# A change to a kernel

A Trainium2 kernel in Tile for eight cores. Each change is traced through the code before it is run; then its result is given, and at the end why.

## The inputs

From the reference program:

~~~python
D_MODEL = 1024
BATCH = 1
SEQ = 512
DEPTH = 1
D_MIX = D_MODEL
D_CONV = D_MIX // 2
D_ATTN = D_MIX - D_CONV
CONV_WIDTH = 3
CONV_GROUPS = 8
HEAD_DIM = 64
V_DIM = 2 * HEAD_DIM
N_HEADS = D_ATTN // V_DIM
Q_WIDTH = N_HEADS * 2 * HEAD_DIM
D_IN = 3 * D_CONV + 2 * Q_WIDTH + N_HEADS * V_DIM
Q_BLOCK = 128
N_EXPERT_GROUPS = 4
EXPERTS_PER_GROUP = 8
TOP_K = 2
D_EXPERT = D_MODEL // 2
EPS = 1e-6
kernel_name = "hymba_conv_diffattn_hmoe_layer"
_drawn_inputs = setup_float32
def setup_float32(seed: int = 0) -> dict:
    key = jax.random.key(0)
    ks = jax.random.split(key, 20)
    f32 = jnp.float32
    G, E, F = N_EXPERT_GROUPS, EXPERTS_PER_GROUP, D_EXPERT
    def nrm(k, shape, scale):
        return jax.random.normal(k, shape, f32) * scale
    return {
        "x": nrm(ks[0], (BATCH, SEQ, D_MODEL), 1.0),
        "attn_norm_g": 1.0 + nrm(ks[1], (DEPTH, D_MODEL), 0.02),
        "w_in": nrm(ks[2], (DEPTH, D_MODEL, D_IN), D_MODEL ** -0.5),
        "conv_w": nrm(ks[3], (DEPTH, CONV_WIDTH, D_CONV), CONV_WIDTH ** -0.5),
        "conv_out_g": 1.0 + nrm(ks[4], (DEPTH, D_CONV), 0.02),
        "q_norm_g": 1.0 + nrm(ks[5], (DEPTH, HEAD_DIM), 0.02),
        "k_norm_g": 1.0 + nrm(ks[6], (DEPTH, HEAD_DIM), 0.02),
        "lambda_q1": nrm(ks[7], (DEPTH, HEAD_DIM), 0.1),
        "lambda_k1": nrm(ks[8], (DEPTH, HEAD_DIM), 0.1),
        "lambda_q2": nrm(ks[9], (DEPTH, HEAD_DIM), 0.1),
        "lambda_k2": nrm(ks[10], (DEPTH, HEAD_DIM), 0.1),
        "attn_subln_g": 1.0 + nrm(ks[11], (DEPTH, V_DIM), 0.02),
        "w_out": nrm(ks[12], (DEPTH, D_MIX, D_MODEL), D_MIX ** -0.5),
        "ffn_norm_g": 1.0 + nrm(ks[13], (DEPTH, D_MODEL), 0.02),
        "w_router_group": nrm(ks[14], (DEPTH, D_MODEL, G), D_MODEL ** -0.5),
        "w_router_expert": nrm(ks[15], (DEPTH, D_MODEL, G * E), D_MODEL ** -0.5),
        "w_exp_gate": nrm(ks[16], (DEPTH, G, E, D_MODEL, F), D_MODEL ** -0.5),
        "w_exp_up": nrm(ks[17], (DEPTH, G, E, D_MODEL, F), D_MODEL ** -0.5),
        "w_exp_down": nrm(ks[18], (DEPTH, G, E, F, D_MODEL), F ** -0.5),
    }
def setup_float32(seed=0):
    import zlib
    import numpy as np
    out = dict(_drawn_inputs(seed))
    spreads = {}
    factors = {'conv_out_g': 9.578,
     'q_norm_g': 2.965,
     'k_norm_g': 3.057,
     'lambda_q2': 4.067,
     'lambda_k2': 6.71,
     'attn_subln_g': 11.789,
     'lambda_q1': 8.0,
     'lambda_k1': 8.0,
     'ffn_norm_g': 5.679}
    for name, (base, spread) in spreads.items():
        noise = np.random.default_rng([zlib.crc32(name.encode()), seed]).standard_normal(out[name].shape)
        drawn = base * np.exp(spread * noise) if base else spread * noise
        out[name] = __import__('jax').numpy.asarray(drawn.astype(out[name].dtype))
    for name, factor in factors.items():
        out[name] = (out[name] * factor).astype(out[name].dtype)
    return out
def setup_inputs():
    return {k: jnp.asarray(v).astype(jnp.bfloat16) for k, v in setup_float32(0).items()}
~~~

## The kernel

This version passes the check below. Parts that the changes do not touch are left out, as marked.

~~~python
import numpy as np
import ml_dtypes
import concourse.bass as bass
from concourse.replica_groups import get_cc_xor_peer_info
from concourse import mybir
F32 = mybir.dt.float32
BF = mybir.dt.bfloat16
AF = mybir.ActivationFunctionType
OP = mybir.AluOpType
AX = mybir.AxisListType
G = [list(range(8))]
EPS = 1e-6
CAP = 64
ORD = [0, 2, 1, 3]
# ... lines 15 to 36 left out
def kernel(tc, ins, outs):
    nc = tc.nc
    V, A, PE, PO, SP = nc.vector, nc.scalar, nc.tensor, nc.gpsimd, nc.sync
# ... lines 40 to 45 left out
    wd = ins["w_exp_down"][0, 0]
    ctab = nc.inline_tensor(_consts(), name="ctab")
    ttab = nc.inline_tensor(_thr(), name="ttab")
    pid = SP.partition_id()
# ... lines 50 to 54 left out
    with ExitStack() as es:
        P = es.enter_context(tc.sbuf_pool(name="main", bufs=1))
        ew = es.enter_context(tc.sbuf_pool(name="ew", bufs=1))
        att_cm = tc.sbuf_pool(name="att", bufs=1)
        S = att_cm.__enter__()
# ... lines 60 to 68 left out
        A.dma_start(out=idt[:], in_=ctab[:, 0:128])
        A.dma_start(out=va[:], in_=ins["attn_norm_g"][0].rearrange("(k p) -> k p", p=128))
        for t in range(4):
            SP.dma_start(out=xs[:, t, :], in_=x[t * 128:(t + 1) * 128, :])
        for kk in range(0, 8, 4):
            for j in range(3):
                SP.dma_start(out=W[:, kk:kk + 4, 128 * j:128 * j + 128], in_=wv[:, kk:kk + 4, bass.ds(1536 + 512 * j + head * 128, 128)])
        for j in range(3):
            SP.dma_start(out=W[:, :, 384 + 64 * j:448 + 64 * j], in_=wv[:, :, bass.ds(512 * j + pid * 64, 64)])
        cst = P.tile([128, 736], BF, name="cst")
        woC = P.tile([128, 4, 1024], BF, name="woC")
        def ldC(c):
            SP.dma_start(out=woC[:, c, :], in_=w_out[0:512, :].rearrange("(r c q) d -> c r q d", c=4, q=16)[c])
        woA = P.tile([128, 4, 1024], BF, name="woA")
        def ldA(i):
            SP.dma_start(out=woA[:, 2 * i:2 * i + 2], in_=w_out[512 + 256 * i:768 + 256 * i, :].rearrange("(h p) d -> p h d", p=128))
        ldC(0)
        vb_ = S.tile([10, 128], BF, name="vb_")
        SP.dma_start(out=vb_[0:8, :], in_=ins["ffn_norm_g"][0].rearrange("(k p) -> k p", p=128))
        for i, nme in enumerate(("q_norm_g", "k_norm_g")):
            SP.dma_start(out=vb_[8 + i:9 + i, :].rearrange("p (j d) -> p j d", j=2), in_=ins[nme][0:1, :].unsqueeze(1).broadcast_to((1, 2, 64)))
        ldC(1)
        vec2 = S.tile([4, 2, 64], BF, name="vec2")
        SP.dma_start(out=vec2[0:3], in_=ins["conv_w"][0, :, bass.ds(pid * 64, 64)].unsqueeze(1).broadcast_to((3, 2, 64)))
        SP.dma_start(out=vec2[3:4], in_=ins["conv_out_g"][:, bass.ds(pid * 64, 64)].unsqueeze(1).broadcast_to((1, 2, 64)))
        thr = P.tile([128, 2], F32, name="thr")
        SP.dma_start(out=thr[:], in_=ttab[bass.ds(pid, 1)].rearrange("o p c -> (o p) c"))
        ldC(2)
        ldC(3)
        ldA(0)
        lq = S.tile([128, 4, 64], BF, name="lq")
        for j, n in enumerate(["lambda_q1", "lambda_k1", "lambda_q2", "lambda_k2"]):
            SP.dma_start(out=lq[:, j, :], in_=ins[n][0:1, :].broadcast_to((128, 64)))
        gs = P.tile([128, 128], BF, name="gs")
# ... lines 103 to 117 stand in the diff
        Wu = [WU[:, e] for e in range(4)]
        def ldw(i, halves=(0, 1)):
            e = i // 2
            t_, s_ = ((Wg, wg), (Wu, wu))[i % 2]
            for f in halves:
                SP.dma_start(out=t_[e][:, 4 * f:4 * f + 4, :], in_=s_[e].rearrange("(k p) f -> p k f", p=128)[:, 4 * f:4 * f + 4, :])
        def gate(i, src, f=0):
            e = i // 2
            PO.tensor_copy((Wg, Wu)[i % 2][e][0:1, 4 * f, 0:1], src)
        identb = idt[:]
        ut = cst[:, 0:128]
        onesb = cst[:, 128:256]
        identf = P.tile([128, 128], F32, name="identf")
        PO.tensor_copy(identf[:], idt[:])
        o64 = S.tile([128, 128], F32, name="o64")
        PO.memset(o64[:], 0.0)
        PO.memset(o64[0:64, 0:64], 1.0 / 64)
        PO.memset(o64[64:128, 64:128], 1.0 / 64)
        epst = P.tile([128, 1], F32, name="epst")
        PO.memset(epst[:], EPS)
        uT = S.tile([128, 258], F32, name="uT")
        PO.memset(uT[0:64, 0:2], 0.0)
        kq = S.tile([128, 128], F32, name="kq")
        PO.iota(kq[:], pattern=[[1, 128]], base=0, channel_multiplier=-1, allow_small_or_imprecise_dtypes=True)
# ... lines 142 to 148 stand in the diff
        kO = S.tile([128, 256], F32, name="kO")
        vO = S.tile([128, 256], F32, name="vO")
        kP = P.tile([128, 256], F32, name="kP")
        vP = P.tile([128, 256], F32, name="vP")
        rA = P.tile([128, 2, 8, 32], BF, name="rA")
        rC = P.tile([128, 4, 128], BF, name="rC")
        mA = P.tile([128, 2, 8, 2, 16], BF, name="mA")
        mC = P.tile([64, 8, 2, 4, 16], BF, name="mC")
        gf = P.tile([128, 10], F32, name="gf")
        gwr = P.tile([128, 4, 2, 36], F32, name="gwr")
        ps_cm = tc.psum_pool(name="ps1", bufs=1)
        Q = ps_cm.__enter__()
        if True:
            def bank(tag, bufs=1, dt=F32, n=512):
                return Q.tile([128, n], dt, name=tag, tag=tag, bufs=bufs)
            def warm(n, dst):
                for i in range(n):
                    PE.matmul(dst, z[:, 0:128], z[:], start=True, stop=True)
            dum = bank("sps", bufs=2)
            warm(4, dum[:])
            PE.matmul(dum[:], z[:, bass.ds(pb * 128, 128)], z[:], start=True, stop=True)
            vp = Q.tile([128, 8], BF, name="vp", tag="tp", bufs=2)
# ... lines 171 to 175 left out
            xT = S.tile([128, 8, 512], BF, name="xT")
            xh = S.tile([128, 8, 512], BF, name="xh")
            xl = S.tile([128, 8, 512], BF, name="xl")
            for t in range(4):
                tp = Q.tile([128, 8, 128], BF, name="tp", tag="tp", bufs=2) if t < 2 else Q.tile([128, 8, 128], BF, name="tp", tag=("cps", "bps")[t - 2], bufs=1)
                for k in range(8):
# ... lines 182 to 190 stand in the diff
                if k % 3 == 2:
                    A.activation(xh[:, k, :], xT[:, k, :], AF.Identity, scale=gT[:, k:k + 1])
                else:
                    V.tensor_scalar(xh[:, k, :], xT[:, k, :], gT[:, k:k + 1], None, op0=OP.mult)
            for t in range(4):
                A.activation(junk[:], xs[:, t, :], AF.Square, scale=1.0 / 32, accum_out=sx[:, t:t + 1])
            rx = S.tile([128, 4], F32, name="rx")
            rstd(rx[:], sx[:], 1.0)
            for k in range(8):
                V.scalar_tensor_tensor(xl[:, k, :], xT[:, k, :], gT[:, k:k + 1], xh[:, k, :], op0=OP.mult, op1=OP.subtract)
            ex = S.tile([128, 4], F32, name="ex")
            V.tensor_scalar(ex[:], sx[:], EPS, EPS, op0=OP.add, op1=OP.mult)
            exq = S.tile([128, 2, 1], F32, name="exq")
            V.tensor_copy(exq[:], ex[:].rearrange("p (t b) -> p t b", b=2)[:, :, bass.ds(vb, 1)])
            rxq = S.tile([128, 2, 1], F32, name="rxq")
            V.tensor_copy(rxq[:], rx[:].rearrange("p (t b) -> p t b", b=2)[:, :, bass.ds(vb, 1)])
            rx2 = S.tile([128, 4], F32, name="rx2")
            V.tensor_tensor(rx2[:], rx[:], rx[:], OP.mult)
            qkv = [bank("qkv0"), bank("qkv1")]
            def projq(xx, first, last, ks=range(8)):
                for k in ks:
                    for t in range(2):
                        PE.matmul(qkv[t][:, 0:384], xx[:, k, bass.ds(pb * 128 + 256 * t, 128)], W[:, k, 0:384], start=(first and k == 0), stop=(last and k == 7))
            cps = bank("cps")
            bps = bank("bps")
            cdst = (cps[:, 0:256], bps[:, 0:256], cps[:, 256:512])
            def convp(j, xx, first, last):
                c0 = 384 + 64 * j
                for k in range(8):
                    for h in range(2):
                        PE.matmul(cdst[j][64 * h:64 * h + 64, :], W[:, k, c0:c0 + 64], xx[:, k, 256 * h:256 * h + 256],
                                  start=(first and k == 0), stop=(last and k == 7), skip_group_check=True)
            projq(xh, True, False)
            projq(xl, False, True, range(6))
            vp2 = Q.tile([128, 10], BF, name="vp2", tag="tp", bufs=2)
            PE.transpose(vp2[:], vb_[:], idt[0:10, 0:10])
            V.tensor_copy(gf[:], vp2[:])
            vp3 = Q.tile([128, 4], BF, name="vp3", tag="tp", bufs=2)
# ... lines 229 to 232 left out
            V.scalar_tensor_tensor(gqk[:], gf[:, 8:9], 0.125, gf[:, 9:10], op0=OP.mult, op1=OP.mult)
            projq(xl, False, True, range(6, 8))
            convp(0, xh, True, False)
            convp(0, xl, False, True)
            lp = S.tile([128, 2, 64], F32, name="lp")
            lqv = lq[:].rearrange("p (j i) d -> p i j d", i=2)
            bm = S.tile([128, 2, 4, 64], F32, name="bm")
            PO.tensor_copy(bm[:, 0], rx2[:].unsqueeze(2).broadcast_to((128, 4, 64)))
            PO.tensor_copy(bm[:, 1], ex[:].unsqueeze(2).broadcast_to((128, 4, 64)))
            for j in range(2):
                PO.tensor_scalar(mask[:, 256 + 128 * j:384 + 128 * j], kq[:], thr[:, j:j + 1], -1e30, op0=OP.is_gt, op1=OP.mult)
# ... lines 244 to 251 stand in the diff
            for t in range(2):
                A.activation(sq[:, t], qkv[t][:, 0:256], AF.Square, scale=0.125)
                V.tensor_reduce(ss[:, t], sq[:, t].rearrange("p (c d) -> p c d", c=4), AX.X, OP.add)
            for t in range(2):
                A.activation(ss[:, t], ss[:, t], AF.Ln, bias=exq[:, t])
            A.activation(ss[:], ss[:], AF.Exp, scale=-0.5)
            for t in range(2):
                V.tensor_scalar(vO[:, 128 * t:128 * t + 128], qkv[t][:, 256:384], rxq[:, t], None, op0=OP.mult)
            def normed(c0):
                for t in range(2):
                    V.tensor_tensor(kn[:, t, 64 * c0:64 * c0 + 128].rearrange("p (c d) -> p c d", d=64), qkv[t][:, 64 * c0:64 * c0 + 128].rearrange("p (c d) -> p c d", d=64),
                                    ss[:, t, c0:c0 + 2].unsqueeze(2).broadcast_to((128, 2, 64)), OP.mult)
            normed(2)
            normed(0)
            tk = Q.tile([128, 256], F32, name="tpk", tag="tp", bufs=2)
            for t in range(2):
                PE.transpose(tk[:, 128 * t:128 * t + 128], kn[:, t, 128:256], identf[:])
            u0 = S.tile([128, 256], F32, name="u0")
            A.copy(u0[:], cps[:, 0:256])
            A.activation(kO[:], tk[:], AF.Identity, scale=gqk[:])
            tq = Q.tile([128, 256], F32, name="tpq", tag="tp", bufs=2)
            for t in range(2):
                PE.transpose(tq[:, 128 * t:128 * t + 128], kn[:, t, 0:128], identf[:])
            qT = S.tile([128, 256], F32, name="qT")
            V.tensor_copy(qT[:], tq[:])
            c1_cm = tc.collective(replica_groups=G, shared_outs=[kP[:], vP[:], rC[:], rA[:]], sems=4)
            cc = c1_cm.__enter__()
            for arm in tc.SwitchCoreId([ET.Pool], n=128):
                pi = get_cc_xor_peer_info(arm.logical, 1, node_id_4=arm.node_id_4)
                for d_, s_, sm in ((kP, kO, cc.sems[0]), (vP, vO, cc.sems[1])):
                    cc.remote_dma(d_[:], s_[:], remote_sem=sm, pid=pi.peer_pid, routing_id=pi.peer_routing_id, dma_engine_mask=pi.peer_dma_mask)
# ... lines 283 to 292 stand in the diff
            A.activation(ls[:], ls[:], AF.Exp)
            nlam = S.tile([128, 1], F32, name="nlam")
# ... lines 295 to 300 stand in the diff
            offs = [(0, 256), (256, 512)]
            sps = {}
            def score(t, c, who):
                if who == 0:
                    sps[t, c] = bank("sps", bufs=2) if t == 0 else bank("tp", bufs=2)
                for b in range(t + 1):
                    PE.matmul(sps[t, c][:, 256 * b + 128 * who:256 * b + 128 * who + 128], qT[64 * c:64 * c + 64, 128 * t:128 * t + 128],
                              (kO, kP)[who][64 * c:64 * c + 64, 128 * b:128 * b + 128], start=True, stop=True, skip_group_check=True)
            def smax(t, c):
                o, n = offs[t]
                j = 2 * t + c
                V.tensor_tensor_reduce(ps_[:, c, o:o + n], sps[t, c][:, 0:n], mask[:, 512 - n:512], scale=-1.0, scalar=3e38, op0=OP.add, op1=OP.min, accum_out=nm[:, j:j + 1])
                A.activation(ps_[:, c, o:o + n], ps_[:, c, o:o + n], AF.Exp, bias=nm[:, j:j + 1], scale=-1.0, accum_out=l[:, j:j + 1])
            el = S.tile([128, 2], F32, name="el")
            def mkdg(t):
                rl = S.tile([128, 1], F32, name="rl%d" % t)
                V.reciprocal(rl[:], l[:, 2 * t + 1:2 * t + 2])
                V.scalar_tensor_tensor(rl[:], rl[:], nlam[:], l[:, 2 * t:2 * t + 1], op0=OP.mult, op1=OP.mult)
                o, n = offs[t]
                V.scalar_tensor_tensor(ps_[:, 0, o:o + n], ps_[:, 1, o:o + n], rl[:], ps_[:, 0, o:o + n], op0=OP.mult, op1=OP.add)
                V.scalar_tensor_tensor(el[:, t:t + 1], l[:, 2 * t:2 * t + 1], EPS, l[:, 2 * t:2 * t + 1], op0=OP.mult, op1=OP.mult)
            rb = bps[:, 256:512]
            for h in range(2):
# ... lines 324 to 336 stand in the diff
            smax(0, 0)
            smax(0, 1)
            smax(1, 0)
            smax(1, 1)
            V.tensor_tensor(uT[:, 2:258], u0[:], cps[:, 256:512], OP.mult)
# ... lines 342 to 346 left out
            V.scalar_tensor_tensor(y[:], uT[:, 1:257], vT2[:, 1:2], y[:], op0=OP.mult, op1=OP.add)
            V.scalar_tensor_tensor(y[:], uT[:, 0:256], vT2[:, 0:1], y[:], op0=OP.mult, op1=OP.add)
            V.tensor_tensor(y[:], y[:], bps[:, 0:256], OP.mult)
            ysq = S.tile([128, 256], F32, name="ysq")
            pts = {}
            def amat(t):
                o, n = offs[t]
                pt = bank("sps", bufs=2)
                for kb in range(n // 128):
                    PE.transpose(pt[:, 128 * kb:128 * kb + 128], ps_[:, 0, o + 128 * kb:o + 128 * kb + 128], identf[:])
                pts[t] = pt
            on, ops = {}, {}
            def pv(t):
                n = offs[t][1]
                op = bank("tp", bufs=2)
# ... lines 362 to 364 left out
            def subln(t):
# ... lines 366 to 371 left out
                V.scalar_tensor_tensor(on[t][:], ops[t][:, 0:128], so[:], g8[:], op0=OP.mult, op1=OP.mult)
            def tpo(t):
                oT = bank("sps", bufs=2)
                PE.transpose(oT[:, 0:128], on[t][:], identf[:])
                oTv = oT[:, 0:128].rearrange("p (s q) -> p s q", q=16)
                A.copy(mA[:, 0, :, t, :], oTv)
# ... lines 378 to 386 stand in the diff
            amat(0)
            A.copy(pT[0][:], pts[0][:, 0:256])
            amat(1)
            pv(0)
# ... lines 391 to 397 stand in the diff
            subln(1)
            A.activation(ry[:], ms[:, 0:256], AF.Ln)
            A.activation(ry[:], ry[:], AF.Exp, scale=-0.5)
            V.scalar_tensor_tensor(y[:], y[:], vT2[:, 3:4], ry[:], op0=OP.mult, op1=OP.mult)
            tpo(0)
# ... lines 403 to 406 left out
            for h in range(2):
                A.copy(mv(h, 0), yv[h])
                V.tensor_tensor(mv(h, 1), yv[h], mv(h, 0), OP.subtract)
            warm(7, bank("qkv1")[:])
            gate(2, mC[0:1, 7, 1, 3, 15:16], 1)
            ldw(2, (1,))
            ldw(3)
            s1, s2 = cc.sems[2:4]
            i2 = cc.remote_dma_broadcast_einops(rA[:], mA[:].rearrange("p l s t q -> p l s (t q)"), remote_sem=s2, rearrange="R p l S f -> S p l R f")
            i1 = cc.remote_dma_broadcast_einops(rC[:], mC[:].rearrange("p s l a q -> p s (l a q)"), remote_sem=s1, rearrange="R (c q) S f -> S (R q) c f", sizes={"q": 16})
            cc.wait_inc(s2, i2, acquire=[rA[:]])
            cc.wait_inc(s1, i1, acquire=[rC[:]])
            c1_cm.__exit__(None, None, None)
        att_cm.__exit__(None, None, None)
        ed = es.enter_context(tc.sbuf_pool(name="ed", bufs=1, reuse_waits="tile"))
        WD = ed.tile([128, 4, 4, 1024], BF, name="WD")
        Wd = [WD[:, e] for e in range(4)]
        hown = P.tile([128, 512], F32, name="hown")
        hb = P.tile([128, 512], BF, name="hb")
        hl_ = P.tile([128, 512], BF, name="hl_")
        ev = [P.tile([128, 4, 512], BF, name="ev%d" % h) for h in range(2)]
        cmb = P.tile([64, 8, 5], F32, name="cmb")
        cb = P.tile([128, 4, 5], F32, name="cb")
        with tc.sbuf_pool(name="own", bufs=1) as S:
            hp = [bank("cps"), bank("qkv1")]
# ... lines 432 to 461 left out
            fs = bank("qkv0")[:, 0:1]
# ... lines 463 to 467 left out
            PE.matmul(fs, ff[:], sh[:], start=True, stop=True)
# ... lines 469 to 472 left out
            V.tensor_scalar(pen[:], lg[:, 0:4], gm[:], -1e30, op0=OP.is_lt, op1=OP.mult)
            M = S.tile([64, 32], F32, name="M")
            V.tensor_tensor(M[:].rearrange("p (g e) -> p g e", g=4), lg[:, 4:36].rearrange("p (g e) -> p g e", g=4), pen[:].unsqueeze(2).broadcast_to((64, 4, 8)), OP.add)
# ... lines 476 to 479 left out
            V.tensor_scalar(ng[:, 1:2], m8[:, 0:1], -1.0, r64, op0=OP.mult, op1=OP.mult)
            V.tensor_scalar(ng[:, 0:1], gm[:], -1.0, r64, op0=OP.mult, op1=OP.mult)
# ... lines 482 to 488 left out
            V.tensor_copy(cmb[:, :, 4], r64.broadcast_to((64, 8)))
            V.tensor_tensor_reduce(ee[:], ee[:], mk[:], scale=1.0, scalar=0.0, op0=OP.mult, op1=OP.add, accum_out=den[:, 1:2])
            V.tensor_tensor(den[:, 2:3], den[:, 0:1], den[:, 1:2], OP.mult)
            V.reciprocal(den[:, 2:3], den[:, 2:3])
            V.tensor_scalar(cmb[:, :, 0:4], ee[:].rearrange("p (s e) -> p s e", e=4), den[:, 2:3], None, op0=OP.mult)
            gate(4, cmb[0:1, 7, 3:4], 1)
# ... lines 495 to 508 stand in the diff
                inc = 0
                for h in range(2):
                    inc += cc.remote_dma_broadcast_einops(ev[h][:], hb[64 * h:64 * h + 64, :], remote_sem=s1, repeat="R (a q) f -> S (R q) a f", sizes={"a": 4})
                i2 = cc.remote_dma_broadcast_einops(cb[:], cmb[:], remote_sem=s2, rearrange="R (a q) S e -> S (R q) a e", sizes={"a": 4})
                cc.wait_inc(s1, inc, acquire=[ev[0][:], ev[1][:]])
                cc.wait_inc(s2, i2, acquire=[cb[:]])
        ps_cm.__exit__(None, None, None)
        with tc.sbuf_pool(name="moe", bufs=1) as S, tc.psum_pool(name="ps3", bufs=1) as Q:
            with tc.issue_after(last_exp.ins):
# ... lines 518 to 520 left out
            pp = Q.tile([128, 4, 4], F32, name="pp", tag="w", bufs=2)
            PE.matmul(pp[:], ut, asg[:], start=True, stop=False, skip_group_check=True)
            for a in range(3):
                for b in range(a + 1, 4):
                    PE.matmul(pp[:, b, :], onesb, asg[:, a, :], start=False, stop=(a == 2), skip_group_check=True)
            pos = S.tile([128, 16], BF, name="pos")
            pn = S.tile([128, 4, 4], F32, name="pn")
            V.tensor_scalar(pn[:], asg[:], -2048.0, 2048.0, op0=OP.mult, op1=OP.add)
            V.tensor_tensor(pos[:].rearrange("p (a e) -> p a e", a=4), pp[:], pn[:], OP.add)
            posf = S.tile([128, 4, 4], F32, name="posf")
            lim = S.tile([128, 7], F32, name="lim")
            PO.iota(lim[:], pattern=[[CAP, 7]], base=CAP, channel_multiplier=0, allow_small_or_imprecise_dtypes=True)
            rhm = S.tile([128, 4, 128], BF, name="rhm")
# ... lines 534 to 551 stand in the diff
            XT = S.tile([128, 8, 256], BF, name="XT")
# ... lines 553 to 569 stand in the diff
                for i, w in enumerate((Wg[e], Wu[e])):
                    for f in range(4):
                        for dk in range(8):
                            PE.matmul(gu[:, i, f, :], w[:, dk, 128 * f:128 * f + 128], XT[:, dk, 64 * e:64 * e + 64], start=(dk == 0), stop=(dk == 7))
                sg = S.tile([128, 4, CAP], F32, name="sg", tag="sg", bufs=2)
                A.activation(sg[:], gu[:, 0], AF.Silu)
                V.tensor_tensor(act[:, e], sg[:], gu[:, 1], OP.mult)
                if e == 0:
                    cp = Q.tile([128, 4], F32, name="cp", tag="dn", bufs=2)
                    for a in range(4):
                        PE.matmul(cp[:], onesb, asg[:, a, :], start=(a == 0), stop=(a == 3))
                    V.tensor_reduce(cnt[:], cp[:], AX.X, OP.max)
                    V.tensor_scalar(lim[:], lim[:], cnt[:], None, op0=OP.is_lt)
                    V.tensor_reduce(cnt[:], lim[:], AX.X, OP.add)
# ... lines 584 to 653 stand in the diff
            fli = S.tile([1, 1], mybir.dt.int32, name="fli")
            V.tensor_reduce(fl[:], flp[:], AX.X, OP.max)
            V.tensor_copy(fli[:], fl[:])
            extra = nc.values_load(fli[0:1, 0:1], min_val=0, max_val=7)
            pxe = S.tile([128, 4, 1], BF, name="pxe")
            cbe = S.tile([128, 4, 1], BF, name="cbe")
            slx = S.tile([128, 4, CAP], BF, name="slx")
            slw = S.tile([128, 4, CAP], BF, name="slw")
            rhx = S.tile([64, 1], F32, name="rhx")
            xg = S.tile([64, 1024], F32, name="xg")
            XTx = S.tile([128, 8, CAP], BF, name="XTx")
            sgx = S.tile([64, 512], F32, name="sgx")
            acx = S.tile([64, 512], BF, name="acx")
            aTx = S.tile([128, 4, CAP], BF, name="aTx")
            sTx = S.tile([64, 4, 128], BF, name="sTx")
            dnx = S.tile([64, 512], BF, name="dnx")
# ... lines 670 to 685 stand in the diff
                        for hh in range(2):
                            gx = bk("yp", 512)
                            for a in range(4):
                                PE.matmul(gx[:], slx[:, a, :], ev[hh][:, a, :], start=(a == 0), stop=(a == 3))
                            V.tensor_scalar(xg[:, 512 * hh:512 * hh + 512], gx[:], rhx[:], None, op0=OP.mult)
                        xq = bk("yp", 512, p=128)[:].rearrange("p (k s) -> p k s", k=8)
                        for dk in range(8):
                            PE.transpose(xq[:, dk, :], xg[:, 128 * dk:128 * dk + 128], identf[0:64, 0:64])
                        V.tensor_tensor(XTx[:], xq, gf[:, 0:8].unsqueeze(2).broadcast_to((128, 8, CAP)), OP.mult)
                        gus = []
                        for w in (WG, WU):
                            gq = bk("yp", 512)
                            for dk in range(8):
                                PE.matmul(gq[:], XTx[:, dk, :], w[:, bass.ds(ie, 1), dk, :].rearrange("p o f -> p (o f)"), start=(dk == 0), stop=(dk == 7))
# ... lines 700 to 720 stand in the diff
~~~

## The check

Each version is built for the chip and then run in the instruction-level simulator with its race detector on. The run must end, and the outputs must be finite and agree with the reference within bounds. A version can fail by a data race, a semaphore race, a deadlock, NaN or inf, wrong values, a read of memory that it has not written, or a refusal by the build. The simulator fills memory that was never written with NaN and refuses most reads of bytes that still belong to an earlier tile. Tile gives a tile its slot at its first write; tiles of one tag take their slots in the order in which the code first writes them, while other ready work may be reordered; a deadlock over slots is found when the kernel is built. The race detector takes semaphore waits and drains, with what follows from them, as order. Queue order serves between TensorE's matmuls and transposes, except in the row-tile case below; on another engine it does not order a compute instruction's write after an earlier compute instruction's read, whatever the distance. It also counts as data races, when nothing orders them, two engines on one PSUM bank and 32-partition quadrant, reads included; two matmuls from different row tiles of one tiling mode into one bank and quadrant; and two Pool instructions in which different Q7 cores both read or both write the same 16 partitions, the cores being counted from each operand's start partition. A wait on an engine's compute instruction covers its earlier compute instructions. Most reads of SBUF or PSUM bytes last written under another tensor's name are refused, padding included.

## Change 1, to the kernel above

~~~diff
--- before.py
+++ after.py
@@ -103,15 +103,10 @@
         SP.dma_start(out=gs[:], in_=ins["attn_subln_g"][0:1, :].broadcast_to((128, 128)))
         xo = P.tile([128, 512], BF, name="xo")
         xov = x.rearrange("(j i s q) d -> s i j q d", j=2, i=2, s=8)
-        for h in range(2):
-            for i in range(2):
-                SP.dma_start(out=xo[64 * h + 32 * i:64 * h + 32 * i + 32, :], in_=xov[bass.ds(pid, 1), i, :, :, 512 * h:512 * h + 512].rearrange("o j q d -> (o j) q d"))
         wrs = [P.tile([128, 4, 2 * n], BF, name="wr%d" % n) for n in (4, 32)]
-        for w, n in zip(wrs, ("group", "expert")):
-            SP.dma_start(out=w[:], in_=ins["w_router_" + n][0].rearrange("(j p k) c -> p j (k c)", j=4, k=2))
         wrg = P.tile([128, 4, 2], BF, name="wrg")
-        SP.dma_start(out=wrg[:], in_=ins["ffn_norm_g"][0].rearrange("(j p k) -> p j k", j=4, k=2))
-        SP.dma_start(out=cst[:], in_=ctab[:, 128:864])
+        def ldx(h, i):
+            SP.dma_start(out=xo[64 * h + 32 * i:64 * h + 32 * i + 32, :], in_=xov[bass.ds(pid, 1), i, :, :, 512 * h:512 * h + 512].rearrange("o j q d -> (o j) q d"))
         WG = ew.tile([128, 4, 8, 512], BF, name="WG")
         WU = ew.tile([128, 4, 8, 512], BF, name="WU")
         Wg = [WG[:, e] for e in range(4)]
@@ -142,7 +137,7 @@
         mask = S.tile([128, 512], F32, name="mask")
         PO.memset(mask[:, 0:256], 0.0)
         ff = P.tile([128, 128], F32, name="ff")
-        iof = P.tile([128, 64], BF, name="iof")
+        iof = P.tile([128, 64, 8], BF, name="iof")
         def rstd(dst, src, scale, n=128):
             A.activation(dst, src, AF.Ln, bias=epst[0:n, :], scale=scale)
             A.activation(dst, dst, AF.Exp, scale=-0.5)
@@ -182,9 +177,6 @@
                     PE.transpose(tp[:, k, :], xs[:, t, 128 * k:128 * k + 128], identb)
                 if t == 1:
                     A.copy(xT[:, :, 128 * t:128 * t + 128], tp[:])
-                elif t == 3:
-                    V.tensor_copy(xT[:, 0:5, 128 * t:128 * t + 128], tp[:, 0:5])
-                    A.copy(xT[:, 5:8, 128 * t:128 * t + 128], tp[:, 5:8])
                 else:
                     V.tensor_copy(xT[:, :, 128 * t:128 * t + 128], tp[:])
             for k in range(8):
@@ -244,8 +236,6 @@
             PO.tensor_tensor(lp[:], lqv[:, 0], lqv[:, 1], OP.mult)
             g8 = S.tile([128, 128], F32, name="g8")
             PO.tensor_scalar(g8[:], gs[:], 0.8, None, op0=OP.mult)
-            PO.tensor_copy(ff[:], cst[:, 256:384])
-            PO.tensor_copy(iof[:], cst[:, 384:448])
             sq = S.tile([128, 2, 256], F32, name="sq")
             ss = S.tile([128, 2, 4], F32, name="ss")
             kn = S.tile([128, 2, 256], F32, name="kn")
@@ -283,10 +273,20 @@
                 assert pi.peer_dma_mask == 0xFFFF
             cc.wait_inc(cc.sems[0], 16, acquire=[kP[:]])
             cc.wait_inc(cc.sems[1], 16, acquire=[vP[:]])
-            PO.tensor_copy(woA[0:1, 2, 0:1], kO[0:1, 255:256])
+            V.tensor_copy(woA[0:1, 2, 0:1], kO[0:1, 255:256])
             ldA(1)
-            ldw(0)
-            ldw(1)
+            ldx(0, 0)
+            ldx(0, 1)
+            ldw(0, (0,))
+            ldx(1, 0)
+            ldx(1, 1)
+            ldw(0, (1,))
+            SP.dma_start(out=wrg[:], in_=ins["ffn_norm_g"][0].rearrange("(j p k) -> p j k", j=4, k=2))
+            for w, n in zip(wrs, ("group", "expert")):
+                SP.dma_start(out=w[:], in_=ins["w_router_" + n][0].rearrange("(j p k) c -> p j (k c)", j=4, k=2))
+            ldw(1, (0,))
+            SP.dma_start(out=cst[:], in_=ctab[:, 128:864])
+            ldw(1, (1,))
             ldw(2, (0,))
             ls = S.tile([128, 2], F32, name="ls")
             V.tensor_reduce(ls[:], lp[:], AX.X, OP.add)
@@ -295,6 +295,8 @@
             V.scalar_tensor_tensor(nlam[:], ls[:, 1:2], -0.2, ls[:, 0:1], op0=OP.add, op1=OP.subtract)
             for w, o, n in zip(wrs, (0, 4), (4, 32)):
                 PO.tensor_tensor(gwr[:, :, :, o:o + n], w[:].rearrange("p j (k c) -> p j k c", k=2), wrg[:].unsqueeze(3).broadcast_to((128, 4, 2, n)), OP.mult)
+            PO.tensor_copy(ff[:], cst[:, 256:384])
+            PO.tensor_copy(iof[:], cst[:, 384:448].unsqueeze(2).broadcast_to((128, 64, 8)))
             ps_ = S.tile([128, 2, 768], F32, name="p_")
             nm = S.tile([128, 4], F32, name="nm")
             l = S.tile([128, 4], F32, name="l")
@@ -324,13 +326,13 @@
                 for t in range(2):
                     PE.matmul(rb[64 * h:64 * h + 64, 128 * t:128 * t + 128], bm[:, 0, 2 * h + t, :], identf[:], start=True, stop=True, skip_group_check=True)
             V.tensor_tensor(u0[:], u0[:], rb, OP.mult)
-            convp(2, xh, True, False)
             for t in range(2):
                 for c in range(2):
                     score(t, c, 0)
             for t in range(2):
                 for c in range(2):
                     score(t, c, 1)
+            convp(2, xh, True, False)
             convp(2, xl, False, True)
             convp(1, xh, True, False)
             convp(1, xl, False, True)
@@ -378,9 +380,6 @@
                 V.tensor_tensor(mA[:, 1, :, t, :], oTv, mA[:, 0, :, t, :], OP.subtract)
             ms = bank("qkv0")
             pT = [S.tile([128, 256], F32, name="pT0"), S.tile([128, 512], F32, name="pT1")]
-            for h in range(2):
-                for t in range(2):
-                    PE.matmul(ms[64 * h:64 * h + 64, 128 * t:128 * t + 128], bm[:, 1, 2 * h + t, :], identf[:], start=(t == 0), stop=False, skip_group_check=True)
             def convms():
                 PE.matmul(ms[:, 0:256], o64[:], ysq[:], start=False, stop=True, skip_group_check=True)
             ry = S.tile([128, 256], F32, name="ry")
@@ -391,7 +390,9 @@
             A.copy(pT[1][:, 0:256], pts[1][:, 0:256])
             A.copy(pT[1][:, 256:512], pts[1][:, 256:512])
             A.activation(ysq[:], y[:], AF.Square)
-            warm(2, bank("qkv1")[:])
+            for h in range(2):
+                for t in range(2):
+                    PE.matmul(ms[64 * h:64 * h + 64, 128 * t:128 * t + 128], bm[:, 1, 2 * h + t, :], identf[:], start=(t == 0), stop=False, skip_group_check=True)
             pv(1)
             convms()
             subln(0)
@@ -495,14 +496,14 @@
             ldw(4, (1,))
             for i in range(5, 8):
                 ldw(i)
-            for h in range(2):
+            for o, n in ((0, 512), (512, 256), (768, 256)):
                 for e in range(4):
-                    SP.dma_start(out=Wd[e][:, :, 512 * h:512 * h + 512], in_=wd[e].rearrange("(k p) f -> p k f", p=128)[:, :, 512 * h:512 * h + 512])
+                    SP.dma_start(out=Wd[e][:, :, o:o + n], in_=wd[e].rearrange("(k p) f -> p k f", p=128)[:, :, o:o + n])
             dum = bank("sps", bufs=2)
             for i in range(6):
                 PE.matmul(dum[:], z[:, 0:128], z[:], start=True, stop=True)
             PE.matmul(dum[0:32, 0:32], mk[:], identf[0:64, 0:32], start=True, stop=True)
-            for i in range(4):
+            for i in range(8):
                 PE.matmul(dum[:], z[:, 0:128], z[:], start=True, stop=True)
             with tc.collective(replica_groups=G, shared_outs=[ev[0][:], ev[1][:], cb[:]], sems=2) as cc:
                 s1, s2 = cc.sems
@@ -534,18 +535,23 @@
             PO.tensor_copy(rhm[:], cb[:, :, 4:5].broadcast_to((128, 4, 128)))
             cbb = S.tile([128, 16], BF, name="cbb")
             PO.tensor_copy(cbb[:].rearrange("p (a e) -> p a e", a=4), cb[:, :, 0:4])
-            sel = S.tile([128, 4, 4, CAP], BF, name="sel")
-            selw = S.tile([128, 4, 4, CAP], BF, name="selw")
-            ae = "p a e s -> p (a e) s"
-            for eng, lo, n in ((V, 0, 8), (V, 8, 8)):
-                eng.tensor_tensor(sel[:].rearrange(ae)[:, lo:lo + n], iof[:].unsqueeze(1).broadcast_to((128, n, CAP)),
-                                  pos[:, lo:lo + n].unsqueeze(2).broadcast_to((128, n, CAP)), OP.is_equal)
-            selw_i = PO.tensor_tensor(selw[:].rearrange(ae), sel[:].rearrange(ae), cbb[:].unsqueeze(2).broadcast_to((128, 16, CAP)), OP.mult)
-            fo = [S.tile([128, 4, 512], BF, name="fo%d" % h) for h in range(2)]
+            dw = Q.tile([128, 512], F32, name="dw", tag="yp", bufs=4)
+            for i in range(4):
+                PE.matmul(dw[:], z[:, 0:128], z[:], start=True, stop=True)
+            sl = [S.tile([128, CAP, 2, 4], BF, name="sl%d" % i) for i in range(2)]
+            sw = [S.tile([128, CAP, 2, 4], BF, name="sw%d" % i) for i in range(2)]
+            sae = "p s a e -> p s (a e)"
+            for i in range(2):
+                V.tensor_tensor(sl[i][:].rearrange(sae), iof[:], pos[:, 8 * i:8 * i + 8].unsqueeze(1).broadcast_to((128, CAP, 8)), OP.is_equal)
+            for i in range(2):
+                PO.tensor_tensor(sw[i][:].rearrange(sae), sl[i][:].rearrange(sae), cbb[:, 8 * i:8 * i + 8].unsqueeze(1).broadcast_to((128, CAP, 8)), OP.mult)
+            sel = [sl[a // 2][:, :, a % 2].rearrange("p s e -> p e s") for a in range(4)]
+            selw = [sw[a // 2][:, :, a % 2].rearrange("p s e -> p e s") for a in range(4)]
+            fo = [S.tile([128, 4, n], BF, name="fo%d" % n_) for n_, n in enumerate((512, 256, 256))]
             rp = Q.tile([128, 256], F32, name="rp", tag="dn", bufs=2)
             rhb = S.tile([128, 256], F32, name="rhb")
             for a in range(4):
-                PE.matmul(rp[:], rhm[:, a, :], sel[:, a].rearrange("p e s -> p (e s)"), start=(a == 0), stop=(a == 3))
+                PE.matmul(rp[:].rearrange("p (e s) -> p e s", e=4), rhm[:, a, :], sel[a], start=(a == 0), stop=(a == 3))
             A.copy(rhb[:], rp[:])
             V.tensor_tensor(posf[:], pp[:], pn[:], OP.add)
             cnt = S.tile([128, 1], F32, name="cnt")
@@ -553,17 +559,20 @@
             for dk in range(8):
                 xp = Q.tile([128, 512], F32, name="xp", tag="w", bufs=2)
                 for a in range(4):
-                    PE.matmul(xp[:, 0:256], ev[dk // 4][:, a, 128 * (dk % 4):128 * (dk % 4) + 128], sel[:, a].rearrange("p e s -> p (e s)"), start=(a == 0), stop=(a == 3))
+                    PE.matmul(xp[:, 0:256].rearrange("p (e s) -> p e s", e=4), ev[dk // 4][:, a, 128 * (dk % 4):128 * (dk % 4) + 128], sel[a], start=(a == 0), stop=(a == 3))
                 V.scalar_tensor_tensor(XT[:, dk, :], xp[:, 0:256], gf[:, dk:dk + 1], rhb[:], op0=OP.mult, op1=OP.mult)
             selT = S.tile([128, 2, 4, 128], BF, name="selT")
             def mkselT(pr):
                 st = Q.tile([128, 4, 128], BF, name="st", tag="dn", bufs=2)
                 for a in range(4):
-                    PE.transpose(st[:, a, :], selw[:, a, 2 * pr:2 * pr + 2].rearrange("p e s -> p (e s)"), identb)
+                    for j in range(2):
+                        PE.transpose(st[64 * j:64 * j + 64, a, :], selw[a][:, 2 * pr + j], identb)
                 V.tensor_copy(selT[:, pr], st[:])
             act = S.tile([128, 4, 4, CAP], BF, name="act")
-            yS = [S.tile([128, 4, 514 - 2 * h], BF, name="yS%d" % h) for h in range(2)]
-            yR = [S.tile([128, 4, 514 - 2 * h], BF, name="yR%d" % h) for h in range(2)]
+            CH = [(0, 512), (512, 256), (768, 256)]
+            NC = range(len(CH))
+            yS = [S.tile([128, 4, n + (2 if i == 0 else 0)], BF, name="yS%d" % i) for i, (o, n) in enumerate(CH)]
+            yR = [S.tile([128, 4, n + (2 if i == 0 else 0)], BF, name="yR%d" % i) for i, (o, n) in enumerate(CH)]
             PO.memset(yS[0][:, :, 512:514], 0.0)
             for e in range(4):
                 gu = Q.tile([128, 2, 4, CAP], F32, name="gu", tag="w", bufs=2)
@@ -584,70 +593,81 @@
                     V.tensor_copy(yS[0][:, 0, 512:513], cnt[:])
                 if e >= 2:
                     mkselT(e - 2)
-            oS = [S.tile([128, 512], BF, name="oS%d" % h) for h in range(2)]
+            oS = [S.tile([128, n], BF, name="oS%d" % i) for i, (o, n) in enumerate(CH)]
             dns = {}
-            def down(h, pr):
+            def down(i, pr):
+                o, n = CH[i]
                 dn = Q.tile([128, 512], F32, name="dn", tag="dn", bufs=2)
                 for f in range(4):
                     for j in range(2):
-                        PE.matmul(dn[64 * j:64 * j + 64, :], act[:, 2 * pr + j, f, :], Wd[2 * pr + j][:, f, 512 * h:512 * h + 512], start=(f == 0), stop=(f == 3), skip_group_check=True)
-                ds_ = S.tile([128, 512], BF, name="dns", tag="dns", bufs=4)
+                        PE.matmul(dn[64 * j:64 * j + 64, 0:n], act[:, 2 * pr + j, f, :], Wd[2 * pr + j][:, f, o:o + n], start=(f == 0), stop=(f == 3), skip_group_check=True)
+                ds_ = S.tile([128, 512], BF, name="dns", tag="dns", bufs=6)
                 if pr == 0:
-                    A.copy(ds_[:], dn[:])
+                    A.copy(ds_[:, 0:n], dn[:, 0:n])
                 else:
-                    V.tensor_copy(ds_[:], dn[:])
-                dns[h, pr] = ds_
-            def scat(h):
-                yps = [Q.tile([128, 512], F32, name="yp", tag="yp", bufs=4) for a in range(4)]
+                    V.tensor_copy(ds_[:, 0:n], dn[:, 0:n])
+                dns[i, pr] = ds_
+            yps = {}
+            def scat0(i):
+                n = CH[i][1]
                 for a in range(4):
-                    PE.matmul(yps[a][:], selT[:, 0, a, :], dns[h, 0][:], start=True, stop=False)
+                    yps[i, a] = Q.tile([128, 512], F32, name="yp", tag="yp", bufs=4)
+                    PE.matmul(yps[i, a][:, 0:n], selT[:, 0, a, :], dns[i, 0][:, 0:n], start=True, stop=False)
+            def scat1(i):
+                n = CH[i][1]
                 for a in range(4):
-                    PE.matmul(yps[a][:], selT[:, 1, a, :], dns[h, 1][:], start=False, stop=True)
-                    if a % 2 == 0:
-                        A.copy(yS[h][:, a, 0:512], yps[a][:])
-                    else:
-                        V.tensor_copy(yS[h][:, a, 0:512], yps[a][:])
-            ov_ = out[0].rearrange("(a p) (h f) -> h p a f", a=4, h=2)
+                    PE.matmul(yps[i, a][:, 0:n], selT[:, 1, a, :], dns[i, 1][:, 0:n], start=False, stop=True)
+                    (A.copy, V.tensor_copy)[a % 2](yS[i][:, a, 0:n], yps[i, a][:, 0:n])
+            ov_ = out[0].rearrange("(a p) d -> p a d", a=4)
+            fins = []
+            def residual():
+                for i, (o, n) in enumerate(CH):
+                    h = o // 512
+                    fin = Q.tile([128, 512], F32, name="fin", tag=("w", "w", "dn")[i], bufs=2)
+                    ph = cst[:, 448 + 128 * h:576 + 128 * h]
+                    PE.matmul(fin[:, 0:n], ph, hb[:, o % 512:o % 512 + n], start=True, stop=False, skip_group_check=True)
+                    PE.matmul(fin[:, 0:n], ph, hl_[:, o % 512:o % 512 + n], start=False, stop=False, skip_group_check=True)
+                    fins.append(fin)
             down(0, 0)
             down(0, 1)
+            scat0(0)
             down(1, 0)
-            scat(0)
+            scat1(0)
             down(1, 1)
-            scat(1)
-            fins = []
-            def exchange(again):
-                with tc.collective(replica_groups=G, shared_outs=[yR[0][:], yR[1][:], fo[0][16:128], fo[1][16:128]], sems=4) as cc:
-                    for h in range(2):
-                        i1 = cc.remote_dma_broadcast_einops(yR[h][:], yS[h][:], remote_sem=cc.sems[h], rearrange="R (S q) a f -> S (R q) a f", sizes={"q": 16})
-                        cc.wait_inc(cc.sems[h], i1, acquire=[yR[h][:]])
-                        if not again:
-                            fin = Q.tile([128, 512], F32, name="fin", tag="w", bufs=2)
-                            ph = cst[:, 448 + 128 * h:576 + 128 * h]
-                            PE.matmul(fin[:], ph, hb[:], start=True, stop=False, skip_group_check=True)
-                            PE.matmul(fin[:], ph, hl_[:], start=False, stop=False, skip_group_check=True)
-                            fins.append(fin)
-                    for h in range(2):
-                        fin = fins[h]
+            scat0(1)
+            down(2, 0)
+            scat1(1)
+            down(2, 1)
+            scat0(2)
+            scat1(2)
+            residual()
+            def exchange():
+                with tc.collective(replica_groups=G, shared_outs=[t[:] for t in yR] + [t[16:128] for t in fo], sems=9) as cc:
+                    for i in NC:
+                        i1 = cc.remote_dma_broadcast_einops(yR[i][:], yS[i][:], remote_sem=cc.sems[i], rearrange="R (S q) a f -> S (R q) a f", sizes={"q": 16})
+                        cc.wait_inc(cc.sems[i], i1, acquire=[yR[i][:]])
+                    for i, (o, n) in enumerate(CH):
+                        fin = fins[i]
                         for a in range(4):
-                            PE.matmul(fin[32 * a:32 * a + 32, :], cst[:, 704:736], yR[h][:, a, 0:512], start=False, stop=True, skip_group_check=True, tile_position=(0, 32 * a))
-                        V.tensor_copy(oS[h][:, 0:256], fin[:, 0:256])
-                        A.copy(oS[h][:, 256:512], fin[:, 256:512])
-                        for a in range(4):
-                            V.tensor_copy(fo[h][0:16, ORD[a], :], oS[h][32 * a:32 * a + 16, :])
+                            PE.matmul(fin[32 * a:32 * a + 32, 0:n], cst[:, 704:736], yR[i][:, a, 0:n], start=False, stop=True, skip_group_check=True, tile_position=(0, 32 * a))
+                        A.copy(oS[i][:], fin[:, 0:n])
                         for arm in tc.SwitchCoreId([ET.Pool], n=128):
                             me = arm.logical % 8
                             base = arm.logical - me
                             if me:
                                 pi = get_cc_xor_peer_info(arm.logical, me, node_id_4=arm.node_id_4)
                                 for a in range(4):
-                                    cc.remote_dma(fo[h][16 * me:16 * me + 16, ORD[a], :], oS[h][32 * a:32 * a + 16, :], remote_sem=cc.sems[2 + h], pid=pi.peer_pid, routing_id=pi.peer_routing_id, dma_engine_mask=pi.peer_dma_mask)
+                                    cc.remote_dma(fo[i][16 * me:16 * me + 16, ORD[a], :], oS[i][32 * a:32 * a + 16, :], remote_sem=cc.sems[3 + i], pid=pi.peer_pid, routing_id=pi.peer_routing_id, dma_engine_mask=pi.peer_dma_mask, local_sem=cc.sems[6 + i])
+                                cc.wait_inc(cc.sems[6 + i], 4 * pi.peer_dma_mask.bit_count(), acquire_for_writing=[oS[i][:]], block_collective=True)
                             else:
                                 tot = sum(get_cc_xor_peer_info(base + r, r, node_id_4=arm.node_id_4).peer_dma_mask.bit_count() for r in range(1, 8))
-                                cc.wait_inc(cc.sems[2 + h], 4 * tot, acquire=[fo[h][16:128]])
+                                cc.wait_inc(cc.sems[3 + i], 4 * tot, acquire=[fo[i][16:128]])
+                        for a in range(4):
+                            V.tensor_copy(fo[i][0:16, ORD[a], :], oS[i][32 * a:32 * a + 16, :])
                     with tc.If(pid == 0):
-                        for h in range(2):
-                            SP.dma_start(out=ov_[h], in_=fo[h][:])
-            exchange(False)
+                        for i, (o, n) in enumerate(CH):
+                            SP.dma_start(out=ov_[:, :, o:o + n], in_=fo[i][:])
+            exchange()
             flp = Q.tile([1, 128], BF, name="flp", tag="dn", bufs=2)
             PE.transpose(flp[:], yR[0][:, 0, 512:513], identb)
             fl = S.tile([1, 1], F32, name="fl")
@@ -670,16 +690,16 @@
             def bk(tag, n, dt=F32, p=64):
                 return Q.tile([p, n], dt, name="x" + tag, tag=tag, bufs={"dn": 2, "yp": 4}[tag])
             with tc.If(extra > 0):
-                for h in range(2):
-                    V.memset(yS[h][:], 0.0)
+                for i in NC:
+                    V.memset(yS[i][:], 0.0)
                 with tc.For_i(0, extra):
                     V.tensor_scalar(posf[:], posf[:], -float(CAP), None, op0=OP.add)
                     with tc.For_i(0, 4) as ie:
                         V.tensor_copy(pxe[:], posf[:, :, bass.ds(ie, 1)])
                         V.tensor_copy(cbe[:], cb[:, :, bass.ds(ie, 1)])
-                        V.tensor_tensor(slx[:], iof[:].unsqueeze(1).broadcast_to((128, 4, CAP)), pxe[:].broadcast_to((128, 4, CAP)), OP.is_equal)
+                        V.tensor_tensor(slx[:], iof[:, :, 0].unsqueeze(1).broadcast_to((128, 4, CAP)), pxe[:].broadcast_to((128, 4, CAP)), OP.is_equal)
                         V.tensor_tensor(slw[:], slx[:], cbe[:].broadcast_to((128, 4, CAP)), OP.mult)
-                        rq = bk("dn", 1)
+                        rq = bk("yp", 1)
                         for a in range(4):
                             PE.matmul(rq[:], slx[:, a, :], rhm[:, a, 0:1], start=(a == 0), stop=(a == 3))
                         V.tensor_copy(rhx[:], rq[:])
@@ -700,21 +720,21 @@
                             gus.append(gq)
                         A.activation(sgx[:], gus[0][:], AF.Silu)
                         V.tensor_tensor(acx[:], sgx[:], gus[1][:], OP.mult)
-                        aq = bk("dn", 256, BF, 128)
+                        aq = bk("yp", 256, BF, 128)
                         for f in range(4):
                             PE.transpose(aq[:, CAP * f:CAP * f + CAP], acx[:, 128 * f:128 * f + 128], idt[0:64, 0:64])
                         V.tensor_copy(aTx[:].rearrange("p f s -> p (f s)"), aq[:])
-                        sq_ = bk("dn", 512, BF)
+                        sq_ = bk("yp", 512, BF)
                         for a in range(4):
                             PE.transpose(sq_[:, 128 * a:128 * a + 128], slw[:, a, :], identb)
                         V.tensor_copy(sTx[:].rearrange("p a t -> p (a t)"), sq_[:])
-                        for h in range(2):
-                            dq = bk("dn", 512)
+                        for i, (o, n) in enumerate(CH):
+                            dq = bk("yp", 512)
                             for f in range(4):
-                                PE.matmul(dq[:], aTx[:, f, :], WD[:, bass.ds(ie, 1), f, 512 * h:512 * h + 512].rearrange("p o f -> p (o f)"), start=(f == 0), stop=(f == 3))
-                            V.tensor_copy(dnx[:], dq[:])
+                                PE.matmul(dq[:, 0:n], aTx[:, f, :], WD[:, bass.ds(ie, 1), f, o:o + n].rearrange("p o f -> p (o f)"), start=(f == 0), stop=(f == 3))
+                            V.tensor_copy(dnx[:, 0:n], dq[:, 0:n])
                             for a in range(4):
                                 yp = bk("yp", 512, p=128)
-                                PE.matmul(yp[:], sTx[:, a, :], dnx[:], start=True, stop=True)
-                                V.tensor_tensor(yS[h][:, a, 0:512], yS[h][:, a, 0:512], yp[:], OP.add)
-                exchange(True)
+                                PE.matmul(yp[:, 0:n], sTx[:, a, :], dnx[:, 0:n], start=True, stop=True)
+                                V.tensor_tensor(yS[i][:, a, 0:n], yS[i][:, a, 0:n], yp[:, 0:n], OP.add)
+                exchange()
~~~

### Trace

1. Hunks in order.
- 103: loads of `xo`, `wrs`, `wrg`, `cst` leave their place; `ldx` is defined.
- 142: `iof` becomes [128, 64, 8] BF.
- 182: the copy for t == 3 goes wholly to V (bank `bps`).
- 244/295: the `ff` and `iof` copies move behind the `gwr` products on Pool.
- - 283: the gate on `woA` moves from Pool to V; the moved loads are issued ahead of and between `ldw` halves.
- 324: `convp(2, xh)` moves behind the scores (bank `cps`).
- 378/391: the `ms` seed matmuls move down; a `warm` on `qkv1` goes.
- 495: `Wd` loads come in three column chunks; more warm matmuls.
- 534/553: `sl`/`sw` lists in layout [s, a, e], `dw` on tag `yp`, strided `sel[a]`, transposes into halves of `st`, three-chunk `yS`, `yR`, `fo`.
- 584: `down`, `scat0`, `scat1`, `residual`, `exchange` with nine semaphores and a local wait.
- 670/700: the overflow loop uses tag `yp` only.

2. Moved loads. Readers of `cst` in print: `ff`, `iof` (both now behind `SP.dma_start(out=cst[:], ...)`), `ut`, `onesb`, and columns 448 and up, all in the last part. `wrs` and `wrg` are read by the `gwr` products, which also come later in the code. `xo` has no printed reader; lines 432 to 461 are left out, and they lie behind `ldx`. Can the queue close a cycle? SP waits at `ldA(1)` for `V.tensor_copy(woA[0:1, 2, 0:1], kO[...])`, which needs only the A write of `kO`. Pool waits at `gwr` for SP. SP does not wait for Pool there. No cycle results.

3. `iof` source: `cst[:, 384:448].unsqueeze(2).broadcast_to((128, 64, 8))` gives 64 x 8, the tile's shape. It is a Pool instruction from partition 0 on both sides, so each core keeps its own 16 partitions.

4. `convp(2, xh, True, False)` starts a group in `cps[:, 256:512]`; `start` clears bits of the whole bank, not data. `A.copy(u0[:], cps[:, 0:256])` stands earlier, and `convp(2, xl, False, True)` now follows directly. The accumulation is intact.

5. `ms`: for each h, t = 0 starts and t = 1 does not. The PSUM page of the Trainium skill says a start clears the written quadrants over the bank, so t = 1 finds clear bits and overwrites; h = 1 touches quadrants 2 and 3 only. `convms()` then adds on columns 0:256, and `pv(1)` lies between without using `ms`. This matches the old sum. The dropped `warm(2, ...)` had no reader.

6. `Wd` chunks (0,512), (512,256), (768,256) cover 1024 columns, so every byte that `down` reads, `o:o + n`, is loaded.

7. Selection. For i = 1, `pos[:, 8:16]` broadcast along s fills `sl[1]` [s, 8] with index 4*(a%2)+e, so `sel[3]` = `sl[1][:, :, 1]` turned to (e, s): a = 3, correct. First trip: `sel[0]` uses `pos[:, 0:4]`. The outputs `rp` and `xp` are viewed as (e, s), 4 x 64 = 256, in step with the old flat order. `cbb[:, 8 * i:8 * i + 8]` pairs the same way in `sw`.

8. Transposes: `st[64 * j:64 * j + 64, a, :]` from `selw[a][:, 2 * pr + j]`, input [128, 64] with step 8, output [64, 128]. Does partition 64 break a rule? Contraction is over all 128 rows, so both halves share a row tile; column tiles are 64 wide, at 0 and 64. The output is bf16 with an even run of 128, starting on a 4-byte boundary, so by the PSUM page pairs land in place. The halves give rows (j, s), which `dns` rows 64*j match. Legal and equal to before.

9. PSUM slots: tags `w` 2, `dn` 2, `yp` 4, eight banks. `dw` is written and never read, so its release needs only PE. `scat0(0)` takes all four `yp`; its tiles are freed by the copies in `scat1(0)`, which precede `scat0(1)` in the code. `scat1(1)` wants `dns[1, 1]`: the kept line `down(1, 1)` stands between `scat1(0)` and `scat0(1)`. `scat1(2)` follows `down(2, 1)`. Six `dns` tiles, six slots. No slot cycle.

10. `residual`: i = 0 uses `hb[:, 0:512]`, i = 1 `hb[:, 0:256]`, i = 2 `hb[:, 256:512]`, with h = 0, 1, 1. Tags `w`, `w`, `dn`: `fin` 2 keeps one `dn` slot, `flp` gets the other. Would the overflow loop need `dn`? `rq`, `aq`, `sq_`, `dq` all now say `bk("yp", ...)`, and at most two `yp` tiles (`gus`) have to be held together. `fins` survive into the second `exchange()`, where `start=False` adds the extra part, as `yS` was zeroed first.

11. Partial tiles: `ds_[:, 0:n]`, `dn[:, 0:n]`, `yps[..][:, 0:n]` are written and read over the same n. `yS[0]` is 514 wide, with columns 512:514 set by `PO.memset`, and the count written by V afterwards. `yS[1]` and `yS[2]` are 256 wide and filled by `scat1`. Nothing unwritten is sent.

12. `exchange`: semaphores 0-2 carry `yR`, 3-5 `fo`, 6-8 local completions: nine, as `sems=9`. Core 0 waits 4*tot, the four DMAs of each of seven peers. A sender waits `4 * pi.peer_dma_mask.bit_count()` on its own `sems[6 + i]`, bumped by four DMAs for each i. Does local completion count per engine like the remote one? The code's 16 for mask 0xFFFF shows that on the remote side; the Trainium skill does not say it for `local_sem`, though it states that each participating engine posts +1. The counts are consistent with that.

13. Is `oS` safe? A writes it, remote DMAs and V only read it, and its rewrite in a second exchange comes behind the `acquire_for_writing` wait on senders; core 0 sends nothing. V's `fo[i][0:16]` copies now come after the switch, disjoint from partitions 16:128. All three broadcasts are traced before any chunk's gather, so no core needs a gather before its peers' sends. No cyclic wait appears.

14. Output: `ov_[:, :, o:o + n]` is [128, 4, n], as `fo[i]`; chunks tile all 1024 columns. In the loop, `iof[:, :, 0]` with step 8 gives 64 values, the old row.

15. Space: growth is 896 bytes for `iof` and 2048 for two `dns` slots. Printed tiles at the end: 98304 for the experts, about 42800 in `main`, about 61400 in `moe`, near 202500 of about 212,800 bytes. Over 9 KB remain, apart from tiles in left-out lines.

16. No fault was met. The riskiest new access is the rewrite of `oS` against the remote reads, closed by `cc.wait_inc(cc.sems[6 + i], ..., acquire_for_writing=[oS[i][:]], block_collective=True)`; what remains open is the counting of `local_sem`. The forecast is that the version passes.

Verdict before the run: it passes the check (chance of passing: 73 in 100).

### Result

The version passed the check.

## Why change 1 passed

A near version read memory that it had not written, or went out of bounds:

~~~text
concourse.bass_interp.WorkerFailure: Worker process crashed during simulation: 1 (exit code 1), 2 (exit code 1), 3 (exit code 1), 4 (exit code 1), 5 (exit code 1), 6 (exit code 1), 7 (exit code 1), 8 (exit code 1)
Worker 1 raised RuntimeError: Attempt to read data for sbuf tensor cst_133 (id: 11) accessed memory that's uninitialized
(The other workers' errors are in this exception's `raised`, and on stderr.)
~~~

From that version to this one:

~~~diff
--- before.py
+++ after.py
@@ -237,6 +237,4 @@
             g8 = S.tile([128, 128], F32, name="g8")
             PO.tensor_scalar(g8[:], gs[:], 0.8, None, op0=OP.mult)
-            PO.tensor_copy(ff[:], cst[:, 256:384])
-            PO.tensor_copy(iof[:], cst[:, 384:448].unsqueeze(2).broadcast_to((128, 64, 8)))
             sq = S.tile([128, 2, 256], F32, name="sq")
             ss = S.tile([128, 2, 4], F32, name="ss")
@@ -298,4 +296,6 @@
             for w, o, n in zip(wrs, (0, 4), (4, 32)):
                 PO.tensor_tensor(gwr[:, :, :, o:o + n], w[:].rearrange("p j (k c) -> p j k c", k=2), wrg[:].unsqueeze(3).broadcast_to((128, 4, 2, n)), OP.mult)
+            PO.tensor_copy(ff[:], cst[:, 256:384])
+            PO.tensor_copy(iof[:], cst[:, 384:448].unsqueeze(2).broadcast_to((128, 64, 8)))
             ps_ = S.tile([128, 2, 768], F32, name="p_")
             nm = S.tile([128, 4], F32, name="nm")
~~~

The easiest place to break was the order of the moved `cst` load against its readers. The change takes `SP.dma_start(out=cst[:], in_=ctab[:, 128:864])` from the front of the kernel and issues it between `ldw(1, (0,))` and `ldw(1, (1,))`. A reader that stays above that line in the code has no earlier write to depend on, so nothing makes it wait. The change therefore also moves `PO.tensor_copy(ff[:], cst[:, 256:384])` and the `iof` copy from `cst[:, 384:448]` to a place behind the `gwr` products, which stand after the load. There Tile sees a write before the read and adds the wait.

The near version differs only in these two lines: they stay after the `g8` product, ahead of the load. Its message names the tensor `cst_133` and says the memory is uninitialized. The first copy, into `ff`, is likely the reader that stopped; the message gives the tensor, not the instruction. The rule, that such a read of memory never written is refused, comes from the check and the message. The other printed readers of `cst`, through `ut`, `onesb` and columns from 448 on, stand far later.

On a chip. No chip run of this version is shown, and a pass in the simulator leaves that open.

The trace in hindsight. The forecast was right. Step 2 decided it: it lists the readers of `cst` and places the `ff` and `iof` copies "both now behind" the load. Step 13 holds: only A writes `oS`, by the copy from `fin`, remote DMAs and V only read it, and the senders' wait is as quoted. Core 0 sends nothing, so the only reads of `oS[i]` that its rewrite has to wait for are V's copies into `fo[i][0:16]`, an order that Tile adds. Step 12's doubt on `local_sem` is settled for the simulator: the run ended with the count `4 * pi.peer_dma_mask.bit_count()`. Step 2 rested on left-out lines for `xo`, and step 15 on a partial space sum; the build accepted the space, and the run met no unwritten read of `xo`. Step 16 ranked `oS` above the `cst` order, which the near run shows to be a live risk.

To carry over. When a load is moved later in a Tile kernel, list every reader of that tile and check that each stands after the load in the code, since a reader left above it has no write to wait for.
